# A change to a kernel

A Trainium2 kernel in Tile. Each change is traced through the code before it is run; then its result is given, and at the end why.

## The inputs

From the reference program:

~~~python
D_MODEL = 1024
BATCH = 1
SEQ = 1024
DEPTH = 1
MLA_HEADS = 8
MLA_Q_LORA = 256
MLA_KV_LORA = 128
MLA_NOPE_DIM = 64
MLA_ROPE_DIM = 32
MLA_V_DIM = 64
ROPE_THETA = 10000.0
Q_BLOCK = 128
SC_DIM = 256
SC_WIDTH = 3
SSD_HEADS = 4
SSD_HEAD_DIM = 64
SSD_GROUPS = 2
SSD_STATE = 128
SSD_CONV_WIDTH = 4
SSD_CHUNK = 128
FFN_DIM = 2816
FFN_CONV_WIDTH = 3
NORM_EPS = 1e-6
MLA_QK_DIM = MLA_NOPE_DIM + MLA_ROPE_DIM
MLA_OUT = MLA_HEADS * MLA_V_DIM
SSD_DIM = SSD_HEADS * SSD_HEAD_DIM
SSD_CONV_DIM = SSD_DIM + 2 * SSD_GROUPS * SSD_STATE
SSD_IN = SSD_DIM + SSD_CONV_DIM + SSD_HEADS
IN_WIDTHS = (MLA_Q_LORA, MLA_KV_LORA, MLA_ROPE_DIM, SC_DIM, SC_DIM, SC_DIM, SSD_IN)
IN_SPLITS = tuple(int(v) for v in np.cumsum(IN_WIDTHS)[:-1])
D_IN = sum(IN_WIDTHS)
D_MIX = MLA_OUT + SC_DIM + SSD_DIM
kernel_name = "hybrid_mla_shortconv_ssd_convffn"
~~~

The reference program's inputs, by name, type and shape:

~~~text
x: float32 [1, 1024, 1024]
positions: int32 [1, 1024]
norm_mix_pre: float32 [1, 1024]
norm_mix_post: float32 [1, 1024]
norm_ffn_pre: float32 [1, 1024]
norm_ffn_post: float32 [1, 1024]
w_in: float32 [1, 1024, 2212]
mla_q_norm: float32 [1, 256]
mla_w_q_up: float32 [1, 256, 768]
mla_kv_norm: float32 [1, 128]
mla_w_kv_up: float32 [1, 128, 1024]
sc_conv_w: float32 [1, 3, 256]
ssd_conv_w: float32 [1, 4, 768]
ssd_conv_b: float32 [1, 768]
ssd_dt_bias: float32 [1, 4]
ssd_a_log: float32 [1, 4]
ssd_d: float32 [1, 4]
ssd_norm: float32 [1, 256]
w_out: float32 [1, 1024, 1024]
ffn_w_up: float32 [1, 1024, 5632]
ffn_conv_w: float32 [1, 3, 5632]
ffn_conv_b: float32 [1, 5632]
ffn_w_down: float32 [1, 2816, 1024]
~~~

## The kernel

This version passes the check below. Parts that the changes do not touch are left out, as marked.

~~~python
import math
from contextlib import ExitStack
import concourse.bass as bass
import concourse.tile as tile
from concourse import mybir
from concourse._compat import with_exitstack
F32 = mybir.dt.float32
F32R = mybir.dt.float32r
BF16 = mybir.dt.bfloat16
I32 = mybir.dt.int32
AF = mybir.ActivationFunctionType
ALU = mybir.AluOpType
PSUM = bass.MemoryType.PSUM
DRAM = bass.MemoryType.DRAM
D = 1024
T = 1024
H = 8
NOPE = 64
ROPE = 32
QK = NOPE + ROPE
VD = 64
FFN = 2816
EPS = 1e-6
SCALE = QK ** -0.5
NEG = -1e30
KD = D // 128
NT = T // 128
NJ = FFN // 128
NQ = 420
_COLS = {}
# ... lines 31 to 35 left out
NCP = _n
@with_exitstack
def trunk(ctx: ExitStack, tc: tile.TileContext, x, xt, pos, cp, cst, amask, gains, wqkv, win, wqn, wqr, wkn,
          wv, wout, wup, wdn, out):
    nc = tc.nc
    pe, act, dve, pool, sp = nc.tensor, nc.scalar, nc.vector, nc.gpsimd, nc.sync
    def newpool(stack, name, bufs=1, **kw):
        if kw.get("space") is not DRAM:
            kw.setdefault("reuse_waits", "tile")
        return stack.enter_context(tc.tile_pool(name=name, bufs=bufs, **kw))
# ... lines 46 to 49 left out
    cpt = const.tile([128, NCP], F32, name="cpt")
    ct = const.tile([128, 384], F32, name="ct")
    post = const.tile([128, NT], I32, name="post")
# ... lines 53 to 56 left out
    ones = const.tile([128, 2], F32, name="ones")
    dve.memset(ones, 1.0)
    def par(name, i=0, w=1):
        c = _COLS[name] + i
        return cpt[:, c:c + w]
    def load_raw(src, w=1024):
        if more and more[2] % 3 == 2:
            raw = more[0].tile([128, 1024], F32, name="xraw")
        else:
            raw = wst.tile([128, 1024], F32, name="raw", bufs=2)
        if more:
            more[2] += 1
        sp.dma_start(out=raw[:, 0:w], in_=src)
        return raw
    more = []
    def split_w(raw, w=1024, eng=None, behind=None):
        if more and more[1] % 4 == 3:
            hi = more[0].tile([128, 1024], F32R, name="xhi")
            lo = more[0].tile([128, 1024], F32R, name="xlo")
        else:
            hi = wst.tile([128, 1024], F32R, name="whi", bufs=3)
            lo = wst.tile([128, 1024], F32R, name="wlo", bufs=3)
# ... lines 79 to 81 left out
        if behind:
            tc.add_manual_dep(hi_.ins, behind.ins.name,
                              mybir.DependencyInfo(mybir.DependencyClass.Sync, mybir.DependencyReason.DATA),
                              reason="GpSimd keeps off while VectorE has short operations")
        (eng or pool).tensor_tensor(out=lo[:, 0:w], in0=raw[:, 0:w], in1=hi[:, 0:w].bitcast(F32), op=ALU.subtract)
        return hi, lo
    def load_w(src, w=1024):
        return split_w(load_raw(src, w), w)
    def mm3(ps, ah, al, bh, bl, start, stop):
        pe.matmul(ps, ah, bh, start=start, stop=False)
        pe.matmul(ps, ah, bl, start=False, stop=False)
        return pe.matmul(ps, al, bh, start=False, stop=stop)
    def rsqrt(sp_, v, n, tag, bufs=2):
        y = sp_.tile([128, n], F32, name=tag + "_y", bufs=bufs)
        t = sp_.tile([128, n], F32, name=tag + "_t", bufs=bufs)
# ... lines 97 to 106 left out
    def rsqrt_act(sp_, v, n, tag, bufs=2):
        y = sp_.tile([128, n], F32, name=tag + "_y", bufs=bufs)
        t = sp_.tile([128, n], F32, name=tag + "_t", bufs=bufs)
        act.activation(t, v, AF.Sqrt)
        dve.reciprocal(out=y, in_=t)
        dve.tensor_tensor(out=t, in0=y, in1=y, op=ALU.mult)
        dve.scalar_tensor_tensor(out=t, in0=t, scalar=-0.5, in1=v, op0=ALU.mult, op1=ALU.mult)
        dve.scalar_tensor_tensor(out=y, in0=t, scalar=1.5, in1=y, op0=ALU.add, op1=ALU.mult)
        return y
# ... lines 116 to 119 left out
    for i in range(4, 8):
        y[i] = yA.tile([128, T], F32, name=f"y{i}")
    acts = ExitStack()
    keep = newpool(acts, "keep")
    qkvT = [keep.tile([128, 2, T], F32R, name="a8", bufs=3) for _ in range(3)]
# ... lines 125 to 127 left out
    def bank(tag="sk"):
        return psA.tile([128, 512], F32, name=tag)
    ah = newpool(a, "ah", side="right")
    hh = ah.tile([128, KD, T], F32R, name="hh")
    hl = ah.tile([128, KD, T], F32R, name="hl")
    al = newpool(a, "al")
    rB = al.tile([128, T], F32, name="rB")
    cq_ss = al.tile([128, 2 * NT], F32, name="cq_ss")
    x_ss = al.tile([128, NT], F32, name="x_ss")
    crs = ExitStack()
    crp = newpool(crs, "crp")
    craw = crp.tile([128, NT, NQ], F32, name="craw")
    rope_d = dram.tile([32, T], F32, name="rope_d")
    krope_d = dram.tile([32, 2, T], F32, name="krope_d")
    qrope_d = dram.tile([2, 128, 2, T], F32, name="qrope_d")
    def mean_square(t):
        xk = st1.tile([128, D], F32, name="xk", bufs=4)
        junk = st1.tile([128, D], BF16, name="junk", bufs=1)
        sp.dma_start(out=xk, in_=x[t * 128:(t + 1) * 128, :])
        act.activation(junk, xk, AF.Square, accum_out=x_ss[:, t:t + 1])
    def angles():
        pf = al.tile([128, NT], F32, name="pf")
        dve.tensor_copy(pf, post)
        ang = al.tile([128, NT, 16], F32, name="ang")
# ... lines 152 to 154 left out
        nn = al.tile([128, NT, 16], F32, name="nn")
# ... lines 156 to 164 left out
        sc = al.tile([128, NT, 32], F32, name="sc")
        hs = al.tile([128, NT, 16], F32, name="hs")
# ... lines 167 to 171 left out
    with ExitStack() as g0:
# ... lines 173 to 175 left out
        zero = st.tile([128, 420], F32R, name="zero", bufs=1)
        dve.memset(zero.bitcast(F32), 0.0)
        for _ in range(10):
            pe.matmul(pq[NT - 1][:, 0:420], zero[:, 0:128], zero, start=True, stop=True)
        for k in range(KD):
            wr = st.tile([128, NQ], F32, name="wr", bufs=3)
            wh = st.tile([128, NQ], F32R, name="wh", bufs=3)
            wl = st.tile([128, NQ], F32R, name="wl", bufs=3)
            xr = st.tile([128, T], F32, name="xr", bufs=3)
# ... lines 185 to 213 left out
    def in_weights(src, behind=None, eng=None):
        return [v_.rearrange("p (k c) -> p k c", k=KD) for v_ in split_w(load_raw(src), eng=eng, behind=behind)]
    def in_half(hf, wh, wl, behind=None):
        ps = bank("bk")
        ts = slice(hf * 512, (hf + 1) * 512)
        for k in range(KD):
            if behind and k == 0:
                mm_ = pe.matmul(ps, wh[:, k, :], hh[:, k, ts], start=True, stop=False)
                tc.add_manual_dep(mm_.ins, behind.ins.name,
                                  mybir.DependencyInfo(mybir.DependencyClass.NoSync, mybir.DependencyReason.DATA),
# ... lines 224 to 232 left out
    if True:
        ms = small.tile([128, NT], F32, name="ms")
        dve.tensor_scalar(out=ms, in0=x_ss, scalar1=1.0 / D, scalar2=EPS, op0=ALU.mult, op1=ALU.add)
        rx = rsqrt(small, ms, NT, "rs")
    def col_to_rows(col, n, stack_pool, dst, tag):
        pt = bank()
        turned = pe.transpose(pt[0:n, 0:128], col, ident)
        sb = stack_pool.tile([n, 128], F32, name="c_sb")
        dr = dram.tile([n, 128], F32, name=tag + "_dr")
        dve.tensor_copy(sb, pt[0:n, 0:128])
        sp.dma_start(out=dr, in_=sb)
        sp.dma_start(out=dst, in_=dr.rearrange("a b -> (a b)").partition_broadcast(dst.shape[0]))
        return turned
    turned = col_to_rows(rx, NT, small, rB, "rx")
    first_tile = [first_half, in_half(1, *first_w, turned)]
    with ExitStack() as g2:
        st = newpool(g2, "st2")
        tb = st.tile([32, T], F32, name="tb")
# ... lines 251 to 256 left out
        jk = st.tile([128, 256], BF16, name="jk")
        jd = st.tile([128, 128], F32, name="jd")
# ... lines 259 to 263 left out
        v2 = st.tile([128, 2, NT], F32, name="v2")
        r2 = st.tile([128, NT], F32, name="r2")
# ... lines 266 to 292 left out
        kr = st.tile([128, NT, 32], F32, name="kr")
        ko = st.tile([128, NT, 32], F32, name="ko")
        kt = st.tile([128, NT, 16], F32, name="kt")
        dve.tensor_tensor(out=kr, in0=craw[:, :, 384:416], in1=rx.unsqueeze(2).broadcast_to([128, NT, 32]),
                          op=ALU.mult)
        lo, hi = slice(0, 16), slice(16, 32)
        for a_, b_, op in ((lo, hi, ALU.subtract), (hi, lo, ALU.add)):
            dve.tensor_tensor(out=ko[:, :, a_], in0=kr[:, :, a_], in1=sc[:, :, lo], op=ALU.mult)
            dve.tensor_tensor(out=kt, in0=kr[:, :, b_], in1=sc[:, :, hi], op=ALU.mult)
            dve.tensor_tensor(out=ko[:, :, a_], in0=ko[:, :, a_], in1=kt, op=op)
        ks = st.tile([32, 2, T], F32R, name="ks")
        for hf in range(2):
# ... lines 305 to 311 left out
        dtv = al.tile([128, NT, 4], F32, name="dtv")
# ... lines 313 to 317 left out
    xbc = [xp.tile([128, 2, T], F32, name=f"xbc{i}") for i in range(3)]
    def in_tile(src, behind=None, eng=None, pp=None):
        if not pp:
            w_ = in_weights(src, behind, eng)
            pp = [in_half(hf, *w_) for hf in range(2)]
        u = ut.tile([128, T], F32, name="u")
        for hf in range(2):
            ts = slice(hf * 512, (hf + 1) * 512)
            dve.tensor_tensor(out=u[:, ts], in0=pp[hf], in1=rB[:, ts], op=ALU.mult)
        return u
    def taps(dst, u, wname, i, width):
        for s in range(1, width):
            dve.scalar_tensor_tensor(out=dst[:, s:T], in0=u[:, 0:T - s], scalar=par(wname, i * width + width - 1 - s),
                                     in1=dst[:, s:T], op0=ALU.mult, op1=ALU.add)
    dve.tensor_tensor(out=dtv, in0=dtv, in1=par("dtb", 0, 4).unsqueeze(1).broadcast_to([128, NT, 4]), op=ALU.add)
    dtf = dtv.rearrange("p c h -> p (c h)")
    e = al.tile([128, 32], F32, name="e")
    s_ = al.tile([128, 32], F32, name="s_")
    s2 = al.tile([128, 32], F32, name="s2")
    po = al.tile([128, 32], F32, name="po")
# ... lines 338 to 350 left out
    av = al.tile([128, 4], F32, name="av")
    act.activation(av, par("alog", 0, 4), AF.Exp)
    adt = al.tile([128, NT, 4], F32, name="adt")
# ... lines 354 to 356 left out
    for i in range(6):
        u = in_tile(win[i], last_sq if i == 2 else None, dve if i == 1 else None, None if i else first_tile)
        if i == 1:
            tc.add_manual_dep(first_tr.ins, marks[2].ins.name,
                              mybir.DependencyInfo(mybir.DependencyClass.NoSync, mybir.DependencyReason.DATA),
                              reason="the norms of c_q and c_kv take that long")
        acc = ut.tile([128, T], F32, name="acc", bufs=1)
        act.activation(acc, u, AF.Identity, scale=par("sdw", i * 4 + 3), bias=par("sdb", i))
        taps(acc, u, "sdw", i, 4)
        if i == 3:
            pa = bank()
            pa_ = pe.matmul(pa[:, 0:32], triu, adf, start=True, stop=True)
            tc.add_manual_dep(pa_.ins, marks[-1].ins.name,
                              mybir.DependencyInfo(mybir.DependencyClass.NoSync, mybir.DependencyReason.DATA),
                              reason="the steps take that long")
            acs = al.tile([128, 32], F32, name="acs")
            dve.tensor_copy(acs, pa[:, 0:32])
            pa2 = bank()
            pe.matmul(pa2[0:32, 0:128], adf, triu, start=True, stop=True)
            acr = al.tile([32, 128], F32, name="acr")
            dve.tensor_copy(acr, pa2[0:32, 0:128])
            acs_d = dram.tile([NT, 4, 128], F32, name="acs_d")
# ... lines 379 to 383 left out
    with ExitStack() as g4:
        st = newpool(g4, "st4")
        tb = [st.tile([128, T], F32, name=f"tb{i}") for i in range(2)]
# ... lines 387 to 393 left out
        for hf in range(2):
# ... lines 395 to 400 left out
            for j in range(2):
                t1 = st.tile([128, 512], F32, name="t1", bufs=2)
                t2 = st.tile([128, 512], F32, name="t2", bufs=1)
                qr = st.tile([128, 2, 512], F32R, name="qr", bufs=2)
                dve.tensor_tensor(out=t1, in0=pp[j], in1=cosT[:, ts], op=ALU.mult)
                dve.tensor_tensor(out=t2, in0=pp[1 - j], in1=sinT[:, ts], op=ALU.mult)
                dve.tensor_tensor(out=t1, in0=t1, in1=t2, op=ALU.subtract if j == 0 else ALU.add)
                act.copy(qr[:, 0, :], t1)
                dve.tensor_tensor(out=qr[:, 1, :], in0=t1, in1=qr[:, 0, :].bitcast(F32), op=ALU.subtract)
                sp.dma_start(out=qrope_d[j, :, :, ts], in_=qr.bitcast(F32))
    ss = ExitStack()
# ... lines 412 to 415 left out
    vs = sd.tile([128, NT], F32, name="vs")
    sq = Bm
    def chunk_in(c):
        cs = slice(c * 128, (c + 1) * 128)
        aB = sd.tile([128, 4, 128], F32, name="aB", bufs=3)
        sp.dma_start(out=aB, in_=acs_d[c].rearrange("h l -> (h l)").partition_broadcast(128))
        dg = sd.tile([128, 4, 128], F32, name="dg", bufs=2)
# ... lines 423 to 432 left out
        xd = sd.tile([128, 4, 64], F32, name="xd", bufs=2)
# ... lines 434 to 436 left out
        if c < NT - 1:
            bt = sd.tile([128, 256], F32, name="bt", bufs=2)
            act.copy(bt, px[:, 256:512])
            xe = sd.tile([128, 4, 64], F32, name="xe", bufs=2)
            dve.tensor_tensor(out=xe, in0=xd, in1=dg[:, :, 127:128].broadcast_to([128, 4, 64]), op=ALU.mult)
        psc = bank()
        for g in range(2):
            scored = pe.matmul(psc[:, g * 128:(g + 1) * 128], Bm[:, g, cs], Cm[:, g, cs], start=True, stop=True)
        dve.tensor_tensor(out=dg.rearrange("p (g r) l -> p g r l", g=2),
                          in0=psc[:, 0:256].rearrange("p (g l) -> p g l", g=2).unsqueeze(2).broadcast_to(
# ... lines 447 to 450 left out
    for c in range(NT):
# ... lines 452 to 455 left out
        if c > 0:
            Cd = sd.tile([128, 4, 128], F32, name="Cd")
# ... lines 458 to 460 left out
        py = bank()
        for h in range(4):
            o = py[(h % 2) * 64:(h % 2) * 64 + 64, (h // 2) * 128:(h // 2) * 128 + 128]
            first_y = pe.matmul(o, xd[:, h, :], M[:, h, :], start=True, stop=c == 0)
            if h == 0 and c < NT - 1:
                tc.add_manual_dep(first_y.ins, ins[c + 1][-1].ins.name,
                                  mybir.DependencyInfo(mybir.DependencyClass.NoSync, mybir.DependencyReason.DATA),
                                  reason="the weights of the chunk's scores take that long")
            if c > 0:
                pe.matmul(o, prev[:, h, :], Cd[:, h, :], start=False, stop=True)
        if c < NT - 1:
            pst = bank()
            for g in range(2):
                pe.matmul(pst[:, g * 128:(g + 1) * 128], bt[:, g * 128:(g + 1) * 128],
                          xe[:, 2 * g:2 * g + 2, :].rearrange("p h q -> p (h q)"), start=True, stop=True)
            new = sd.tile([128, 4, 64], F32, name="prev", bufs=2)
            pv = pst[:, 0:256].rearrange("p (h q) -> p h q", h=4)
# ... lines 478 to 488 left out
    def mean_squares():
        dve.tensor_tensor(out=sq[:, 0, :], in0=sq[:, 0, :], in1=sq[:, 1, :], op=ALU.add)
        pm = bank()
        for c in range(NT):
            first_sum = pe.matmul(pm[:, 2 * c:2 * c + 2], sq[:, 0, c * 128:(c + 1) * 128], ones, start=True, stop=True)
            if c == 0:
                tc.add_manual_dep(first_sum.ins, marks[-1].ins.name,
# ... lines 496 to 500 left out
        col_to_rows(rs, NT, small, rB2 := sd.tile([128, T], F32, name="rB2"), "r2")
# ... lines 502 to 505 left out
    for i in range(2):
# ... lines 507 to 509 left out
        acc = ut.tile([128, T], F32, name="acc", bufs=1)
# ... lines 511 to 518 left out
    for i in range(4):
        y[i] = yB.tile([128, T], F32, name=f"y{i}")
# ... lines 521 to 524 left out
    def sbank(tag):
        return (pss if tag == "S" else psb).tile([128, 512], F32, name=tag, bufs={"po": 1, "pt": 3, "S": 4}[tag])
    vp = newpool(b, "vp")
    bk = newpool(b, "bk")
    KQ = [[bk.tile([QK + 32 * i, 2, T], F32R, name=f"{n}{i}") for n in "KQ"] for i in (1, 0)][::-1]
    Kt, Qt = zip(*KQ)
    def odd_rows():
        with tc.issue_after(wv_lo.ins):
            pool.memset(Kt[1][32:64].bitcast(F32), 0.0)
        sp.dma_start(out=Kt[1][0:ROPE].bitcast(F32), in_=krope_d)
    pool.memset(Qt[1][32:64].bitcast(F32), 0.0)
    rope0 = (NOPE, 0)
    mstrip = bk.tile([128, T], F32, name="mstrip")
    sp.dma_start(out=mstrip, in_=amask)
    sp.dma_start(out=Kt[0][NOPE:NOPE + ROPE].bitcast(F32), in_=krope_d)
    pdz = [[bk.tile([128, 512], F32R, name=f"pd{i}{j}") for j in range(2)] for i in range(2)]
    for i in range(2):
        for j in range(2):
            pool.memset(pdz[i][j][:, 0:128].bitcast(F32), 0.0)
    lsum = bk.tile([128, H, NT], F32, name="lsum")
    wvb = [bk.tile([128, 512], F32R, name=f"wv{i}") for i in range(2)]
    raw = load_raw(wv, 512)
    act.copy(wvb[0], raw[:, 0:512])
    wv_lo = pool.tensor_tensor(out=wvb[1], in0=raw[:, 0:512], in1=wvb[0].bitcast(F32), op=ALU.subtract)
    def values(q, V, g):
        t = 2 * g
        pv = sbank("pt")
        for u in range(2):
            ts = slice((t + u) * 128, (t + u + 1) * 128)
            ds = slice(q * 256, (q + 1) * 256)
            mm3(pv[:, u * 256:(u + 1) * 256], kvT[:, 0, ts], kvT[:, 1, ts], wvb[0][:, ds], wvb[1][:, ds], True,
                True)
        pvv = pv.rearrange("p (u h d) -> p u h d", u=2, h=4)
        act.copy(V[:, t:t + 2, :, 0:64], pvv)
        dve.tensor_tensor(out=V[:, t:t + 2, :, 64:128], in0=pvv, in1=V[:, t:t + 2, :, 0:64].bitcast(F32),
                          op=ALU.subtract)
# ... lines 561 to 566 left out
    def first_rows(K, hf, src):
        ts = slice(hf * 512, (hf + 1) * 512)
        act.copy(K[0:64, 0, ts], src[0:64, :])
        return dve.tensor_tensor(out=K[0:64, 1, ts], in0=src[0:64, :], in1=K[0:64, 0, ts].bitcast(F32),
                                 op=ALU.subtract)
    def project(pr):
        cs = slice(pr * 128, (pr + 1) * 128)
        kst = wk_.tile([128, T], F32, name="kst")
        qst = wk_.tile([128, T], F32, name="qst")
        rest = []
        for hf in range(2):
            ts = slice(hf * 512, (hf + 1) * 512)
            pk = sbank("S")
            mm3(pk, wkh[:, cs], wkl[:, cs], kvT[:, 0, ts], kvT[:, 1, ts], True, True)
            if pr:
                act.copy(kst[:, ts], pk)
# ... lines 583 to 585 left out
        for hf in range(2):
# ... lines 587 to 592 left out
            else:
                last = first_rows(Qt[0], hf, pq_)
                rest.append((qst, ts, pq_))
        for dst, ts, ps in rest:
            (dve.tensor_copy if dst is qst else act.copy)(dst[64:128, ts], ps[64:128, :])
        stage[pr] = kst, qst
        return None if pr else last
    def prepare(h):
# ... lines 601 to 603 left out
        K, Q = Kt[eo], Qt[eo]
        rows = slice(eo * 64, eo * 64 + 64)
        for dst, src in ((K, stage[pr][0]), (Q, stage[pr][1])) if h else ():
            pool.tensor_copy(dst[rows, 0, :], src[rows, :])
            last = pool.tensor_tensor(out=dst[rows, 1, :], in0=src[rows, :], in1=dst[rows, 0, :].bitcast(F32),
                                      op=ALU.subtract)
        for j in range(2):
# ... lines 611 to 613 left out
    def a8(own):
        return own.tile([128, 4, 512], F32R, name="a8", bufs=3 if own is keep else 11)
    ysp = {}
    def split_y(tp, kh, own, ks=range(4)):
        ts = slice(tp * 256, (tp + 1) * 256)
        if ks[0] == 0:
            ysp[tp, kh] = a8(own)
        w_ = ysp[tp, kh]
        for k in ks:
            act.copy(w_[:, k, 0:256], y[4 * kh + k][:, ts])
            dve.tensor_tensor(out=w_[:, k, 256:512], in0=y[4 * kh + k][:, ts], in1=w_[:, k, 0:256].bitcast(F32),
                              op=ALU.subtract)
    def scores(h, g):
        K, Q = Kt[h % 2], Qt[h % 2]
        P = []
        wide = g > 1
        m = wk_.tile([128, 2 + 2 * wide], F32, name=f"m{wide}", bufs=4)
        for jj in range(2):
# ... lines 632 to 634 left out
            p = wk_.tile([128, T], F32, name="P", bufs=7)
            first = n if n <= 512 else min(512, n - 256)
            for c, (c0, e_) in enumerate(((0, first), (first, n - first))[:1 + wide]):
                S = sbank("S")
                w = max(256, e_)
                last_score[0] = mm3(S[:, 0:w], Q[:, 0, qs], Q[:, 1, qs], K[:, 0, c0:c0 + w], K[:, 1, c0:c0 + w], True, True)
                last_red[0] = dve.tensor_tensor_reduce(out=p[:, c0:c0 + e_], in0=S[:, 0:e_],
                                                       in1=mstrip[:, T - n + c0:T - n + c0 + e_], scale=-SCALE,
# ... lines 643 to 652 left out
    def transposed(P, g, kk):
# ... lines 654 to 662 left out
        else:
            pth = wk_.tile([128, 512], F32R, name="pth", bufs=2)
            ptl = wk_.tile([128, 512], F32R, name="ptl", bufs=2)
# ... lines 666 to 675 left out
    def weighted(h, g, kk, V, pth, ptl, parts):
        last = orders[h == H - 1].index(g) % 2
        if not last and kk == 0:
            po[0] = sbank("S" if (h, g) == (H - 1, 3) else "po")
        o = po[0][:, (g % 2) * 256:(g % 2 + 1) * 256]
        for z, (kb, c0) in enumerate(parts):
            pe.matmul(o, V[:, kb, h % 4, :], pth[:, c0:c0 + 256], start=kk == 0 and z == 0, stop=False)
            pe.matmul(o, V[:, kb, h % 4, :], ptl[:, c0:c0 + 256], start=False, stop=kk == g and z == 1)
        if last and kk == g:
            pr, eo = divmod(h, 2)
            G = g // 2
            tmp = wk_.tile([64, 512], F32, name="tmp")
            act.copy(tmp, po[0][64:128, :])
            dve.tensor_tensor(out=y[pr][eo * 64:eo * 64 + 64, G * 512:(G + 1) * 512], in0=po[0][0:64, :], in1=tmp,
                              op=ALU.add)
            if eo and G == (h < H - 1):
                normalise(pr)
    def normalise(pr):
        li = wk_.tile([128, 2 * NT], F32, name="li")
        dve.reciprocal(out=li, in_=lsum[:, 2 * pr:2 * pr + 2, :].rearrange("p a b -> p (a b)"))
        pt = sbank("pt")
        pe.transpose(pt[0:16, 0:128], li, ident)
        lr = wk_.tile([16, 128], F32, name="lr")
        dve.tensor_copy(lr, pt[0:16, 0:128])
        ld = dram.tile([2, T], F32, name="ld", bufs=2)
        rows_out[0] = sp.dma_start(out=ld.rearrange("a (j q) -> (a j) q", q=128), in_=lr)
        lB = wk_.tile([128, T], F32, name="lB")
        for eo in range(2):
            spread[0] = sp.dma_start(out=lB[eo * 64:(eo + 1) * 64, :], in_=ld[eo].partition_broadcast(64))
        dve.tensor_tensor(out=y[pr], in0=y[pr], in1=lB, op=ALU.mult)
    wk = {}
    cnt = [0]
    rows_out = [None]
    po, last_exp, spread, last_score, last_red = [None], [None], [None], [None], [None]
    queue = []
    def drain(n):
        while len(queue) > n:
            weighted(*queue.pop(0))
    def out_part(po_, t, k, wh, wl, ki):
        w_ = ysp[t // 2, k // 4][:, k % 4, :]
        c0 = (t % 2) * 128
        for dh in range(2):
            ds = slice(dh * 512, (dh + 1) * 512)
            mm_ = mm3(po_[dh], w_[:, c0:c0 + 128], w_[:, 256 + c0:384 + c0], wh[:, ds], wl[:, ds], ki == 0, ki == 7)
        return mm_
    LATE = [(6, 2), (6, 3), (7, 3), (7, 2)]
    prepared = prepare(0)
    odd_rows()
    orders = (0, 1, 2, 3), (3, 2, 1, 0)
    steps = [(h, g) for h in range(H) for g in orders[h == H - 1]]
    ahead = [scores(*steps[i]) for i in range(1)]
    for i, (h, g) in enumerate(steps):
        if i % 4 == 0:
            if h % 4 == 0:
                drain(0)
                V = vp.tile([128, NT, 4, 128], F32R, name="V")
                for g_ in range(3):
                    values(h // 4, V, g_)
                with tc.issue_after(last_score[0].ins):
                    for g_ in range(3, 4):
                        values(h // 4, V, g_)
            if h + 1 < H:
                prepared = prepare(h + 1)
        if i + 1 < len(steps):
            ahead.append(scores(*steps[i + 1]))
        P = ahead.pop(0)
        if i + 1 == len(steps):
            raw = [load_raw(wout[k]) for k in (4, 5)]
            with tc.issue_after(prepared.ins):
                for k in (4, 5):
                    wk[k] = split_w(raw[k - 4])
            po_first = [sbank("S"), sbank("S")]
            out_part(po_first, 0, 4, *wk[4], 0)
        for kk in range(g + 1):
            queue.append((h, g, kk, V, *transposed(P, g, kk)))
            drain(2)
        if (h, g) in LATE:
            n_ = LATE.index((h, g))
            with tc.issue_after(last_red[0].ins):
                split_y(n_ // 2 * 2, 1, keep, (0, 1) if n_ % 2 == 0 else (2, 3))
    drain(0)
    b.close()
    ac = newpool(acts, "ac", bufs=11)
    more.extend((newpool(acts, "wx"), 2, 0))
    psc = newpool(cpool, "psc", space=PSUM)
    ncb = 3
    def cbank():
        nonlocal ncb
        ncb = (ncb + 1) % 6
        return psc.tile([128, 512], F32, name="cb", bufs=2) if ncb < 2 else pss.tile([128, 512], F32, name="S", bufs=4)
    x2_st = {}
    cw = ExitStack()
    with tc.issue_after(rows_out[0].ins), tc.issue_after(last_exp[0].ins):
        wk[6] = split_w(load_raw(wout[6]), eng=dve)
    with tc.issue_after(spread[0].ins):
        wk[7] = split_w(load_raw(wout[7]), eng=dve)
    split_y(0, 0, keep)
    split_y(2, 0, ac)
    korder = ((4, 5, 6, 7, 0, 1, 2, 3), (1, 2, 3, 0, 7, 6, 5, 4), (6, 5, 4, 7, 0, 1, 2, 3))
    def out_weights(g):
        r = {k: wk[k] for k in korder[g][:3 if g else 4]}
        for k in korder[g][len(r):]:
            r[k] = split_w(load_raw(wout[k]), eng=dve if k % 2 or not g else pool)
        wk.clear()
        wk.update(r)
        return r
    def out_products(g, grp, ws, hook=None):
        po = [po_first if t == 0 else [cbank(), cbank()] for t in grp]
        for ki, k in enumerate(korder[g]):
            for i, t in enumerate(grp):
                if (ki, t) == (0, 0):
                    continue
                mm_ = out_part(po[i], t, k, *ws[k], ki)
                if hook and (ki, i) == (6, 0):
                    with tc.issue_after(mm_.ins):
                        hook()
        return po
    grps = ((0, 1, 4), (5, 2, 3), (6, 7))
    with tc.issue_after(spread[0].ins), tc.issue_after(last_exp[0].ins):
        ws = out_weights(0)
    po = out_products(0, grps[0], ws)
    for tp, kh in ((1, 0), (3, 0), (1, 1), (3, 1)):
        split_y(tp, kh, ac)
    ypool_s.close()
    rs_ = ExitStack()
    cmr = newpool(rs_, "cmr", side="right")
    cxk = newpool(rs_, "cxk", side="right")
    cgp = newpool(rs_, "cgp", side="right")
    gpost = cgp.tile([128, D], F32, name="gpost")
    sp.dma_start(out=gpost, in_=gains[0].partition_broadcast(128))
    cwk = newpool(cw, "cwk")
    gpre = cwk.tile([128, D], F32, name="gpre")
    sp.dma_start(out=gpre, in_=gains[1].partition_broadcast(128))
    ops = {"11": [a8(ac), a8(ac)], "21": [a8(ac), a8(ac)]}
    hrow = [None] * NT
    H0, H1 = slice(0, 512), slice(512, 1024)
    def put(nm, src, t):
        if nm not in ops:
            own = {"T2": (keep, keep), "22": (keep, ac)}.get(nm, (ac, ac))
            ops[nm] = [a8(o_) for o_ in own]
        ts = slice((t % 4) * 128, (t % 4 + 1) * 128)
        pt = psc.tile([128, 512], F32, name="tp", bufs=2)
        for q in range(4):
            pe.transpose(pt[:, q * 128:(q + 1) * 128], src[:, q * 128:(q + 1) * 128], ident)
        hA, hB = ops[nm]
        ptv = pt.rearrange("p (k t) -> p k t", k=4)
        act.copy(hA[:, :, ts], ptv)
        dve.tensor_tensor(out=hB[:, :, ts], in0=ptv, in1=hA[:, :, ts].bitcast(F32), op=ALU.subtract)
    def sum_put(nm, t, eng, late=False):
        h0, h1 = hrow[t - 4], hrow[t]
        if nm == "22":
            put(nm, h1[:, H1], t)
            return
        if nm == "T1":
            dst, a_, b_ = h1[:, H0], h1[:, H0], h0[:, H0]
        elif nm == "T2":
            dst, a_, b_ = h1[:, H0], h1[:, H1], h1[:, H0]
        elif nm == "T3":
            dst, a_, b_ = h0[:, H0], h1[:, H0], h0[:, H0]
        else:
            dst = cwk.tile([128, 512], F32, name="t4", bufs=2) if t < 6 else h0[:, H1]
            a_, b_ = h0[:, H1], h1[:, H0]
        eng.tensor_tensor(out=dst, in0=a_, in1=b_, op=ALU.subtract)
        if late:
            return dst
        put(nm, dst, t)
    def load_x(grp):
        r = []
        for t in grp:
            for dh in range(2):
                xk = cxk.tile([128, 512], F32, name="xk", bufs=5)
                act.dma_start(out=xk, in_=x[t * 128:(t + 1) * 128, dh * 512:(dh + 1) * 512])
                r.append(xk)
        return r
    def norms(grp, po, xks):
        jk = cwk.tile([128, 512], BF16, name="jk2")
        n = len(grp)
        def mean(ss):
            v = cwk.tile([128, 3], F32, name="v1", bufs=2)
            dve.tensor_tensor(out=v[:, 0:n], in0=ss[:, 0:n, 0], in1=ss[:, 0:n, 1], op=ALU.add)
            dve.tensor_scalar(out=v[:, 0:n], in0=v[:, 0:n], scalar1=1.0 / D, scalar2=EPS, op0=ALU.mult, op1=ALU.add)
            return rsqrt_act(cwk, v[:, 0:n], n, f"rn{n}")
        ss1 = cwk.tile([128, 3, 2], F32, name="ss1", bufs=2)
        ss2 = cwk.tile([128, 3, 2], F32, name="ss2", bufs=2)
        for i, t in enumerate(grp):
            if t in (0, 4, 6, 7):
                m = cwk.tile([128, D], F32, name="mxa", bufs=2)
            elif t in (1, 5):
                m = cmr.tile([128, D], F32, name="mxb", bufs=2)
            else:
                m = cwk.tile([128, D], F32, name="mxc", bufs=2)
            hrow[t] = m
            for dh in range(2):
                ds = slice(dh * 512, (dh + 1) * 512)
                act.activation(jk, po[i][dh], AF.Square, accum_out=ss1[:, i, dh:dh + 1])
                dve.tensor_tensor(out=m[:, ds], in0=po[i][dh], in1=gpost[:, ds], op=ALU.mult)
        r1 = mean(ss1)
        for i, t in enumerate(grp):
            m = hrow[t]
            for dh in range(2):
                ds = slice(dh * 512, (dh + 1) * 512)
                dve.scalar_tensor_tensor(out=m[:, ds], in0=m[:, ds], scalar=r1[:, i:i + 1], in1=xks[2 * i + dh],
                                         op0=ALU.mult, op1=ALU.add)
                act.activation(jk, m[:, ds], AF.Square, accum_out=ss2[:, i, dh:dh + 1])
            x2_st[t] = act.dma_start(out=out[t * 128:(t + 1) * 128, :], in_=m)
        r2 = mean(ss2)
        rows = [(c_, t) for c_ in (H0, H1) for t in grp]
        for c_, t in rows:
            m, i = hrow[t][:, c_], grp.index(t)
            dve.scalar_tensor_tensor(out=m, in0=m, scalar=r2[:, i:i + 1], in1=gpre[:, c_], op0=ALU.mult, op1=ALU.mult)
        def puts():
            for c_, t in rows:
                if t < 4:
                    put("11" if c_ is H0 else "21", hrow[t][:, c_], t)
        return puts
    xks = load_x(grps[0])
    ws = out_weights(1)
    puts = norms(grps[0], po, xks)
    t1 = sum_put("T1", 4, pool, True)
    def first_puts():
        puts()
        put("T1", t1, 4)
        sum_put("T2", 4, pool)
    po = out_products(1, grps[1], ws, first_puts)
    xks = load_x(grps[1])
    ws = out_weights(2)
    sum_put("22", 4, None)
    sum_put("T3", 4, pool)
    t4 = sum_put("T4", 4, pool, True)
    norms(grps[1], po, xks)()
    sum_put("T1", 5, dve)
    sum_put("T2", 5, dve)
    sum_put("22", 5, None)
    sum_put("T3", 5, dve)
    t5 = sum_put("T4", 5, dve, True)
    po = out_products(2, grps[2], ws)
    xks = load_x(grps[2])
    g_d = dram.tile([NJ, 128, T], F32, name="g_d")
    NE = 3
    fr = ExitStack()
    def half(w, c):
        return [v_[:, c].rearrange("p (k c) -> p k c", k=4) for v_ in w]
    def first_weights(j, rg):
        ta = split_w(rg)
        return {"11": half(ta, H0), "12": half(ta, H1)}
    wts = [first_weights(j, load_raw(wup[j])) for j in range(NE)]
    norms(grps[2], po, xks)()
    rs_.close()
    fa = newpool(fr, "fa", side="right")
    fu = newpool(fr, "fu", side="right")
    def raws(j):
        ru = load_raw(wup[NJ + j])
        return load_raw(wup[j]), ru
    def sab_raws(j):
        own = [(fa, fa), (None, None), (fa, None)][j]
        r = []
        for pl, src, w in zip(own, (wup[j], wup[NJ + j]), (512, 1024)):
            if pl:
                r.append(pl.tile([128, 1024], F32, name="cg", bufs=2))
                sp.dma_start(out=r[-1][:, 0:w], in_=src[:, 0:w])
            else:
                r.append(load_raw(src[:, 0:w], w))
        return r
    def wide_split():
        if more[1] % 4 == 3:
            r = more[0].tile([128, 1024], F32R, name="xhi"), more[0].tile([128, 1024], F32R, name="xlo")
        else:
            r = wst.tile([128, 1024], F32R, name="whi", bufs=3), wst.tile([128, 1024], F32R, name="wlo", bufs=3)
        more[1] += 1
        return r
    def half_split():
        return (ft.tile([128, 512], F32R, name="hh_", bufs=2), ft.tile([128, 512], F32R, name="hl_", bufs=2))
    def low(eng, lo, src, hi):
        eng.tensor_tensor(out=lo, in0=src, in1=hi.bitcast(F32), op=ALU.subtract)
    def ew(eng, dst, a_, b_, op):
        eng.tensor_tensor(out=dst, in0=a_, in1=b_, op=op)
    SUB, ADD = ALU.subtract, ALU.add
    def sab_weights(w, rg, ru, eng):
        ew(eng, ru[:, H0], ru[:, H0], ru[:, H1], ADD)
        ew(eng, ru[:, H1], ru[:, H0], rg[:, H0], SUB)
        tb = split_w(ru, eng=dve)
        w.update({"S1": half(tb, H0), "S2": half(tb, H1)})
    def scd_weights(w, rg, ru):
        eng = dve
        ew(dve, rg[:, H1], rg[:, H1], ru[:, H1], SUB)
        ew(dve, ru[:, H0], rg[:, H0], ru[:, H0], SUB)
        ew(dve, rg[:, H1], rg[:, H1], ru[:, H0], ADD)
        d_ = half_split()
        act.copy(d_[0], rg[:, H1])
        low(eng, d_[1], rg[:, H1], d_[0])
        c_ = split_w(ru, eng=eng)
        w.update({"S3": half(c_, H0), "22": half(c_, H1), "S4": half(d_, H0)})
    def product(ps, a_, b_, w, start, c=slice(0, 512)):
        wh, wl = w[a_]
        hA, hB = ops[b_]
        for k in range(4):
            for i, (l_, r_) in enumerate(((wh, hA), (wh, hB), (wl, hA))):
                pe.matmul(ps[:, c], l_[:, k, :], r_[:, k, c], start=start and k == 0 and i == 0,
                          stop=k == 3 and i == 2, skip_group_check=not start or c.stop - c.start < 512)
    def conv(dst, i, u):
        act.activation(dst, u, AF.Identity, scale=par("fcw", i * 3 + 2), bias=par("fcb", i))
        taps(dst, u, "fcw", i, 3)
    def pair_first(j, w):
        ug = fu.tile([128, T], F32, name="ug", bufs=3)
        b_ = cbank()
        product(b_, "11", "11", w, True)
        act.copy(ug[:, H0], b_)
        a_ = cbank()
        product(a_, "12", "21", w, True)
        ew(dve, ug[:, H0], a_, ug[:, H0], ADD)
        return ug, b_
    def pair_s4(w, ug, b_, c_, uu):
        product(c_, "S4", "22", w, False)
        ew(dve, ug[:, H1], c_, ug[:, H1], ADD)
        product(b_, "S3", "T3", w, False)
        ew(dve, uu[:, H1], b_, uu[:, H1], ADD)
    def gated(j, ug, uu, cg, cu):
        if j < NJ - 2:
            ew(dve, uu, cg, cu, ALU.mult)
            sp.dma_start(out=g_d[j], in_=uu)
        else:
            ew(dve, ug, cg, cu, ALU.mult)
            late_g.append((j, ug))
    late_g = []
    fst = [pair_first(j, wts[j]) for j in range(NE)]
    for j in range(NE):
        sab_weights(wts[j], *sab_raws(j), dve)
    for nm in ("T1", "T2", "22", "T3", "T4"):
        if nm == "T4":
            put("T4", t4, 4)
            put("T4", t5, 5)
        for t in (6, 7):
            sum_put(nm, t, dve)
    cb_ = []
    for c in (slice(0, 256), slice(256, 512)):
        if c.start:
            cw.close()
            fs = ExitStack()
            ft = newpool(fs, "ft")
        for j in range(NE):
            if c.start == 0:
                cb_.append(cbank())
            product(cb_[j], "S1", "T1", wts[j], c.start == 0, c)
        for j in range(NE):
            ug, b_ = fst[j]
            product(b_, "S2", "T2", wts[j], False, c)
            act.copy(ug[:, 512 + c.start:512 + c.stop], b_[:, c])
    class Pair:
        pass
    cu_ = []
    for j in range(NE):
        uu = ft.tile([128, T], F32, name="uu", bufs=3)
        act.copy(uu[:, H1], cb_[j])
        cu_.append((cb_[j], uu))
    def identity(dst, i, u):
        act.activation(dst, u, AF.Identity, scale=par("fcw", i * 3 + 2), bias=par("fcb", i))
    for j in range(NE):
        scd_weights(wts[j], *raws(j))
        pair_s4(wts[j], *fst[j], *cu_[j])
        if j:
            q = Pair()
            q.ug, q.b, _, q.uu = *fst[j - 1], *cu_[j - 1]
            product(q.b, "22", "T4", wts[j - 1], False)
            q.cg = fa.tile([128, T], F32, name="cg", bufs=2)
            conv(q.cg, j - 1, q.ug)
            act.activation(q.cg, q.cg, AF.Silu)
            if j == 1:
                act.copy(q.uu[:, H0], q.b)
                q.cu = ft.tile([128, T], F32, name="cu")
# ... lines 1045 to 1052 left out
    def begin(n, td, tc_, ta, s1w):
        n.ug = fu.tile([128, T], F32, name="ug", bufs=3)
        n.w = {"11": half(ta, H0), "12": half(ta, H1), "S1": half(s1w, H0), "S2": half(td, H0),
               "S4": half(td, H1), "S3": half(tc_, H0), "22": half(tc_, H1)}
        n.b = cbank()
        product(n.b, "11", "11", n.w, True)
        act.copy(n.ug[:, H0], n.b)
    def second(n):
        n.c = cbank()
        n.uu = ft.tile([128, T], F32, name="uu", bufs=3)
        product(n.c, "S1", "T1", n.w, True)
        act.copy(n.uu[:, H1], n.c)
    n = Pair()
    ta = wide_split()
    act.copy(ta[0], rg)
    s1 = ft.tile([128, 512], F32, name="s1")
# ... lines 1069 to 1084 left out
    cu = ft.tile([128, T], F32, name="cu")
    identity(cu, NJ + 1, prev.uu)
    p.cg = fa.tile([128, T], F32, name="cg", bufs=2)
# ... lines 1088 to 1091 left out
    a_ = psc.tile([128, 512], F32, name="tp", bufs=2)
    product(a_, "12", "21", n.w, True)
    rg, ru = rg_n, load_raw(wup[NJ + NE + 1])
    taps(cu, prev.uu, "fcw", NJ + 1, 3)
# ... lines 1096 to 1098 left out
    for j in range(NE, NJ):
# ... lines 1100 to 1103 left out
        act.copy(prev.uu[:, H0], prev.b)
        if a_ is not None:
            ew(dve, p.ug[:, H0], a_, p.ug[:, H0], ADD)
        if more_:
            s1 = ft.tile([128, 512], F32, name="s1")
# ... lines 1109 to 1115 left out
        cu = ft.tile([128, T], F32, name="cu")
        identity(cu, NJ + j - 1, prev.uu)
        product(p.b, "S2", "T2", p.w, False)
        act.copy(p.ug[:, H1], p.b)
        if more_:
# ... lines 1121 to 1124 left out
        if final_:
            p.c = cbank()
            p.uu = fu.tile([128, T], F32, name="ug", bufs=3)
            product(p.c, "S1", "T1", p.w, True)
            act.copy(p.uu[:, H1], p.c)
            product(p.b, "S3", "T3", p.w, False)
# ... lines 1131 to 1135 left out
        if more_:
            p.cg = fa.tile([128, T], F32, name="cg", bufs=2)
# ... lines 1138 to 1150 left out
            if j < NJ - 2:
                second(n)
                a_ = psc.tile([128, 512], F32, name="tp", bufs=2)
            else:
                a_ = cbank()
            product(a_, "12", "21", n.w, True)
            if j < NJ - 2:
                rg, ru = raws(j + 2)
# ... lines 1159 to 1161 left out
    cgs = [fa.tile([128, T], F32, name="cg", bufs=2) for _ in range(2)]
# ... lines 1163 to 1173 left out
    acc = [ab.tile([128, D], F32, name=f"acc{t}") for t in range(NT)]
    X = {}
    def load_x(i, p_):
        x_ = X[i, p_] = xp[i].tile([128, 1024], F32, name=f"x{i}")
        r_, c_ = 2 * p_ + (i in (2, 4)), H1 if i > 2 else H0
        sp.dma_start(out=x_[:, H0], in_=g_d[r_][:, c_])
        return sp.dma_start(out=x_[:, H1], in_=wdn[r_][:, H0 if i < 3 else H1])
    def store_late():
        j, g = late_g.pop(0)
        return sp.dma_start(out=g_d[j], in_=g)
    nsplit = 0
    def slot(where=None):
        nonlocal nsplit
        if isinstance(where, tuple):
            return [xp[i].tile([128, 1024], F32, name=f"x{i}").bitcast(F32R) for i in where]
        i = nsplit % 6 if where is None else where
        nsplit += where is None
        if i < 3:
            return wst.tile([128, 1024], F32R, name="whi", bufs=3), wst.tile([128, 1024], F32R, name="wlo", bufs=3)
        pl = dka if i < 5 else dkb
        return pl.tile([128, 1024], F32R, name="oh"), pl.tile([128, 1024], F32R, name="ol")
    def split(src, where=None):
        o = slot(where)
        act.copy(o[0], src)
        low(dve, o[1], src, o[0])
        return o
    O = {}
    def load_next(i, p_):
        if p_ in chunks[0]:
            load_x(i, p_ + n0)
            if p_ == chunks[0][-1] and p_ + 1 + n0 in chunks[1]:
                load_x(i, p_ + 1 + n0)
    def s1t1(p_):
        y_ = X["s", p_] = wst.tile([128, 1024], F32, name="raw", bufs=2)
        ew(dve, y_[:, H0], X[3, p_][:, H0], X[4, p_][:, H0], ADD)
        ew(dve, y_[:, H1], X[3, p_][:, H1], X[1, p_][:, H1], SUB)
    def s3t3(p_):
        ew(dve, X[3, p_][:, H0], X[1, p_][:, H0], X[3, p_][:, H0], SUB)
        ew(dve, X[3, p_][:, H1], X[4, p_][:, H1], X[3, p_][:, H1], SUB)
    def s2t2(p_):
        ew(dve, X[1, p_][:, H0], X[4, p_][:, H0], X[3, p_][:, H0], SUB)
        ew(dve, X[1, p_][:, H1], X[1, p_][:, H1], X[3, p_][:, H1], ADD)
    def s4t4(p_):
        ew(dve, X[2, p_], X[2, p_], X[1, p_], SUB)
        load_next(1, p_)
    SRC = {"P2": ((2, 0), (2, 0)), "P1": ((1, 0), (1, 0)), "P5": (("s", 1), ("s", 1)), "P6": ((1, 1), (1, 1)),
           "P7": ((3, 1), (3, 1)), "P3": ((2, 1), (4, 0)), "P4": ((4, 0), (2, 1))}
    SUMS = {"P5": s1t1, "P7": s3t3, "P6": s2t2, "P3": s4t4}
    def tok(ps, t, ol, or_, start, stop, more_):
        ts = slice(t * 128, (t + 1) * 128)
        for i, (l_, r_) in enumerate(((ol[0], or_[0]), (ol[0], or_[1]), (ol[1], or_[0]))):
            pe.matmul(ps[t], l_[:, ts], r_[:, H1], start=start and i == 0, stop=stop and i == 2,
                      skip_group_check=more_)
# ... lines 1227 to 1247 left out
    LEAD = 4
    before = {}
    def do(k, f, *a_):
        before.setdefault(max(k, 0), []).append((f, a_))
    for ci, ch in enumerate(chunks):
        k0 = at["P2", ch[0]]
# ... lines 1254 to 1271 left out
    def prepare_to(k):
        nonlocal nu
        while nu < len(units) and units[nu][1] <= k + (LEAD if nu < z_ else 6 if nu < z_ + 12 else 3):
            (i, v, p_), k_ = units[nu]
            O[i, v, p_] = split(X[i, p_], places.get(nu))
            nu += 1
            if (i, v) in ((2, 1), (3, 1), (4, 0)):
                load_next(i, p_)
    def gather(ps, t, row, c, copy):
        dst = acc[row + t][:, c]
        if copy:
            act.copy(dst, ps[t])
        else:
            ew(dve, dst, ps[t], dst, ADD)
    FULL = slice(0, 1024)
    def squares(t, c):
        jk = fin.tile([128, 512], BF16, name="fjk")
        act.activation(jk, acc[t][:, c], AF.Square, accum_out=ssd_[:, t, c is H1:(c is H1) + 1])
    def scales(t, n=1):
        v = fin.tile([128, 4], F32, name="fv", bufs=2)[:, 0:n]
        ew(dve, v, ssd_[:, t:t + n, 0], ssd_[:, t:t + n, 1], ADD)
        dve.tensor_scalar(out=v, in0=v, scalar1=1.0 / D, scalar2=EPS, op0=ALU.mult, op1=ALU.add)
        return rsqrt_act(fin, v, n, f"fr{n}")
    def after_x2(t, d_):
        tc.add_manual_dep(d_.ins, x2_st[t].ins.name,
                          mybir.DependencyInfo(mybir.DependencyClass.Sync, mybir.DependencyReason.DATA),
                          reason="the residual's rows lie in the output")
    def finish(t, r, *cs):
        for c in cs:
            dve.scalar_tensor_tensor(out=acc[t][:, c], in0=acc[t][:, c], scalar=r, in1=gfin[:, c], op0=ALU.mult,
                                     op1=ALU.mult)
            after_x2(t, pool.dma_start(out=out[t * 128:(t + 1) * 128, c], in_=acc[t][:, c], accum_op=ALU.add))
    prepare_to(-2)
    act.copy(last[2][:, H0], b_last)
# ... lines 1306 to 1309 left out
    def ready(k):
        for f, a_ in before.get(k, ()):
            f(*a_)
        prepare_to(k)
    def EARLY(ci, q_, stop):
        return stop and q_ in ("P1", "P7")
    for k, (bk_, q_, p_) in enumerate(steps):
# ... lines 1317 to 1323 left out
        if first:
            pool_ = psb_ if bk_ == "b" else psc_
            bank[bk_] = [pool_.tile([128, 512], F32, name="p" + bk_) for _ in range(4)]
# ... lines 1327 to 1340 left out
        if not ci and q_ == "P4" and p_ == ch[0]:
# ... lines 1342 to 1346 left out
            gfin = fin.tile([128, D], F32, name="gfin")
            sp.dma_start(out=gfin, in_=gains[2].partition_broadcast(128))
            ssd_ = fin.tile([128, NT, 2], F32, name="ssd")
# ... lines 1350 to 1363 left out
    x7 = fin.tile([128, D], F32, name="x7")
    after_x2(7, sp.dma_start(out=x7, in_=out[7 * 128:8 * 128, :]))
    g7 = fin.tile([128, D], F32, name="g7")
    tiny = fin.tile([128, 24], F32, name="tiny")
# ... lines 1368 to 1371 left out
    ends = ps[3], psc_.tile([128, 512], F32, name="pc")
    g6 = fin.tile([128, D], F32, name="g6")
# ... lines 1374 to 1377 left out
    def root(c, base, ss):
        v, y_, t_ = (tiny[:, c + i:c + i + 1] for i in range(3))
        act.activation(t_, ss, AF.Sqrt, scale=1.0 / D, bias=base)
        dve.scalar_tensor_tensor(out=v, in0=ss, scalar=1.0 / D, in1=base, op0=ALU.mult, op1=ALU.add)
        dve.reciprocal(out=y_, in_=t_)
        dve.scalar_tensor_tensor(out=t_, in0=y_, scalar=v, in1=y_, op0=ALU.mult, op1=ALU.mult)
        return y_, t_
    for t in range(3):
        for p_ in ch:
            tok(ps, t, O[4, 0, p_], O[2, 1, p_], False, p_ == ch[-1], True)
        gather(ps, t, 4, H0, False)
        squares(4 + t, H0)
# ... lines 1390 to 1396 left out
        else:
            act.activation(g6, g6, AF.Copy, scale=y_)
            after_x2(6, pool.dma_start(out=out[6 * 128:7 * 128, :], in_=g6, accum_op=ALU.add))
    base, v1 = v0[:, 3:4], tiny[:, 18:19]
    for i, c in enumerate(halves):
# ... lines 1402 to 1410 left out
        jk = fin.tile([128, 512], BF16, name="fjk")
# ... lines 1412 to 1420 left out
_INS = ("x", "xt", "pos", "cp", "cst", "amask", "gains", "wqkv", "win", "wqn", "wqr", "wkn", "wv", "wout",
        "wup", "wdn")
def _layout(i):
    import numpy as np
    f = np.float32
    L = {}
# ... lines 1427 to 1430 left out
    cp = np.zeros((128, NCP), f)
    def put(name, arr, at=0):
        c = _COLS[name] + at
        cp[:, c:c + arr.shape[1]] = arr
    def cols(v):
        return np.asarray(v).reshape(-1, 128).T
    put("gmix", cols(i["norm_mix_pre"][0]))
    for name, key, n, w in (("scw", "sc_conv_w", 2, 3), ("sdw", "ssd_conv_w", 6, 4), ("fcw", "ffn_conv_w", 44, 3)):
        put(name, np.asarray(i[key])[0].reshape(w, n, 128).transpose(2, 1, 0).reshape(128, n * w))
    put("sdb", cols(i["ssd_conv_b"][0]))
    put("fcb", cols(i["ffn_conv_b"][0]))
    put("qn", cols(i["mla_q_norm"][0]))
    put("kvn", cols(i["mla_kv_norm"][0]))
    put("sdn", cols(i["ssd_norm"][0]))
    put("dsk", cols(np.repeat(np.asarray(i["ssd_d"])[0], 64)))
    put("dtb", np.broadcast_to(np.asarray(i["ssd_dt_bias"])[0], (128, 4)))
    put("alog", np.broadcast_to(np.asarray(i["ssd_a_log"])[0], (128, 4)))
    inv = (1.0 / (10000.0 ** (np.arange(0, ROPE, 2, dtype=np.float64) / ROPE))).astype(f)
    put("invf", np.broadcast_to(inv, (128, 16)))
    L["cp"] = cp
    r = np.arange(128)
# ... lines 1452 to 1458 left out
    def ctile(m):
        k = m.shape[0] // 128
        return m.reshape(k, 128, m.shape[1]).transpose(1, 0, 2).reshape(128, k * m.shape[1])
# ... lines 1462 to 1477 left out
def kernel(**inputs):
    import concourse.bacc as _bacc
    from concourse.bass_utils import run_bass_kernel_spmd as _run
    arrays = _layout(inputs)
    nc = _bacc.Bacc("TRN2", target_bir_lowering=False, num_devices=1)
    args = [nc.dram_tensor("in_" + k, v.shape, mybir.dt.from_np(v.dtype), kind="ExternalInput").ap()
            for k, v in arrays.items()]
    o = nc.dram_tensor("out_0", (T, D), F32, kind="ExternalOutput").ap()
    with tile.TileContext(nc) as tc:
        trunk(tc, *args, o)
    r = _run(nc, [{"in_" + k: v for k, v in arrays.items()}], core_ids=[0])
    return r.results[0]["out_0"].reshape(1, T, D)
~~~

## The check

Each version is built for the chip and then run in the instruction-level simulator with its race detector on. The run must end, and the outputs must be finite and agree with the reference within bounds. A version can fail by a data race, a semaphore race, a deadlock, NaN or inf, wrong values, a read of memory that it has not written, or a refusal by the build. The simulator fills memory that was never written with NaN and refuses most reads of bytes that still belong to an earlier tile. Tile gives a tile its slot at its first write; tiles of one tag take their slots in the order in which the code first writes them, while other ready work may be reordered; a deadlock over slots is found when the kernel is built.

## Change 1, to the kernel above

~~~diff
--- before.py
+++ after.py
@@ -821,6 +821,7 @@
         ptv = pt.rearrange("p (k t) -> p k t", k=4)
         act.copy(hA[:, :, ts], ptv)
         dve.tensor_tensor(out=hB[:, :, ts], in0=ptv, in1=hA[:, :, ts].bitcast(F32), op=ALU.subtract)
+    t2s = {}
     def sum_put(nm, t, eng, late=False):
         h0, h1 = hrow[t - 4], hrow[t]
         if nm == "22":
@@ -829,12 +830,13 @@
         if nm == "T1":
             dst, a_, b_ = h1[:, H0], h1[:, H0], h0[:, H0]
         elif nm == "T2":
-            dst, a_, b_ = h1[:, H0], h1[:, H1], h1[:, H0]
+            t2s[t] = cwk.tile([128, 512], F32, name="t4", bufs=2) if t == 4 else h1[:, H0]
+            dst, a_, b_ = t2s[t], h1[:, H1], h1[:, H0]
         elif nm == "T3":
-            dst, a_, b_ = h0[:, H0], h1[:, H0], h0[:, H0]
+            dst, a_, b_ = h0[:, H0], t2s[t], h0[:, H0]
         else:
             dst = cwk.tile([128, 512], F32, name="t4", bufs=2) if t < 6 else h0[:, H1]
-            a_, b_ = h0[:, H1], h1[:, H0]
+            a_, b_ = h0[:, H1], t2s[t]
         eng.tensor_tensor(out=dst, in0=a_, in1=b_, op=ALU.subtract)
         if late:
             return dst
@@ -891,11 +893,11 @@
     xks = load_x(grps[0])
     ws = out_weights(1)
     puts = norms(grps[0], po, xks)
-    t1 = sum_put("T1", 4, pool, True)
+    t1, t2 = (sum_put(nm, 4, pool, True) for nm in ("T1", "T2"))
     def first_puts():
         puts()
         put("T1", t1, 4)
-        sum_put("T2", 4, pool)
+        put("T2", t2, 4)
     po = out_products(1, grps[1], ws, first_puts)
     xks = load_x(grps[1])
     ws = out_weights(2)
~~~

### Trace

1. The diff, hunk by hunk.
 - Hunk 1: a Python dict `t2s`, defined beside `put` and before `sum_put`.
 - Hunk 2: the T2 branch chooses its destination, a `cwk` tile of tag `t4` (bufs=2) for t=4 and `h1[:, H0]` otherwise. T3 and T4 take `t2s[t]` in place of `h1[:, H0]`.
 - Hunk 3: T2 for t=4 is computed on GpSimd straight after T1, before `out_products(1, ...)`. The hook now calls only `put("T2", t2, 4)`. No PSUM tag, bank or hand-written wait changes.

2. Values for t=4, with h0=`hrow[0]` and h1=`hrow[4]`. Write a0,b0 for h0's halves and a1,b1 for h1's. T1 writes `h1[:, H0]` = a1-a0. T2 then reads `a_`=b1 and `b_`=`h1[:, H0]`=a1-a0, giving b1-a1+a0 in the new tile. The old code formed the same value, but in place. The generator runs T1 before T2, so the read-after-write on `h1[:, H0]` is traced in the right order.

3. Does the early T2 damage T1 before its transpose? The old in-place T2 had to follow `put("T1", t1, 4)`. The new destination is separate, so `h1[:, H0]` still holds a1-a0 when the hook transposes it. No later line writes that half of `hrow[4]`. This closes on the changed `dst`.

4. T3 for t=4: `h0[:, H0]` = T2-a0 with T2 from `t2s[4]`. Its write to `h0[:, H0]` comes after `puts()`, which transposes `hrow[0][:, H0]` for "11", and after T1's read. T4: `h0[:, H1]`-`t2s[4]` = b0-T2. Both would be wrong had they kept reading `h1[:, H0]`, now T1; the diff redirects both.

5. Other trips. t=5: `sum_put("T2", 5, dve)` stores `hrow[5][:, H0]` in `t2s[5]`, then T3 and T4 read it. t=6,7: the loop order "T1","T2","22","T3","T4" sets `t2s[6]` and `t2s[7]` two names before the first read. Each is the same slice as before. No key is read unset, and "22" still reads `h1[:, H1]`, which nobody overwrites.

6. Slots of tag `t4`: how many tiles now? Three: t2, then `t4`, then `t5`; for t=6,7 T4 uses `h0[:, H1]`. In order of first write, t2 takes slot 0 and `t4` takes slot 1. `t4` stays live until `put("T4", t4, 4)` in the late loop. `t5` therefore needs slot 0. The accessors of t2 are its write, the four transposes in `put("T2", t2, 4)`, the T3 subtraction and the T4 subtraction for t=4. All are written before `t5 = sum_put("T4", 5, dve, True)`. The T4 operation itself holds both slots, reading 0 and writing 1, which two buffers allow.

7. Can the wait for slot 0 form a cycle? VectorE's `t5` waits for GpSimd's T4 for t=4 and for TensorE's T2 transposes. The transposes sit in the hook at `(ki, i) == (6, 0)` of `out_products(1)`. The results of that call are already needed by `norms(grps[1], po, xks)`, ahead of `t5`. GpSimd's T3 waits for the "11" transposes, in the same hook. Its even-k splits of `out_weights(2)` wait for weights consumed by the products of `out_products(2)`. None of them needs `t5` or the later T4 puts. Body lines of `split_w` are partly left out, but its printed slots and engines are unchanged.

8. Slots of `mxa` (bufs=2): tiles 6 and 7 reuse those of 0 and 4. The last reads of `hrow[0]` and `hrow[4]` (T3, T4, "22") are before `norms(grps[2], ...)`, and `t2s[4]` is not a view of `hrow[4]`, so no late access keeps it alive.

9. Moving T2 out of `tc.issue_after(mm_.ins)`: that block adds edges only on TensorE, the engine of `mm_`, so a GpSimd subtraction lost no edge. The transposes stay inside. T2 needs the scaled `h1[:, H1]`, written by the `rows` loop of `norms` before it.

10. GpSimd after GpSimd: T2 reads what T1 just wrote. The Trainium skill's GPSIMD engine reference warns of stale bytes when a different core wrote the partitions; here each core keeps its own 16 partitions, and Tile orders the overlap. All operands are SBUF fp32 [128,512] starting at partition 0, legal for GpSimd and for `pe.transpose`.

11. Names and space: `put` slices `src[:, q * 128:...]`, which the tile allows as it does for `t4`. `first_puts` runs inside `out_products` before `t2` could be rebound. The tag's size and bufs are unchanged, so no bytes are added. `cwk` is closed only after the T4 puts.

12. Weighing: no fault was found. The riskiest access is `t5`'s first write into the slot of t2, closed by T3 and T4 for t=4 being written before it and depending on nothing later. The forecast is a pass, with a small remainder for a scheduling cycle in the slots.

Verdict before the run: it passes the check (chance of passing: 90 in 100).

### Result

The version passed the check. It also gave the right result on a Trainium2 chip.

## Why change 1 passed

A near version was refused by the build:

~~~text
ValueError: Not enough space for pool "cwk" with 27.4375 kb per partition, max_allocated=0 in MemoryType.SB. There was 26.375 kb per partition left
  Pool allocated at kernel.py:45
  line 1489, in kernel: trunk(tc, *args, o)
~~~

From that version to this one:

~~~diff
--- before.py
+++ after.py
@@ -831,5 +831,5 @@
             dst, a_, b_ = h1[:, H0], h1[:, H0], h0[:, H0]
         elif nm == "T2":
-            t2s[t] = cwk.tile([128, 512], F32, name="t2") if t == 4 else h1[:, H0]
+            t2s[t] = cwk.tile([128, 512], F32, name="t4", bufs=2) if t == 4 else h1[:, H0]
             dst, a_, b_ = t2s[t], h1[:, H1], h1[:, H0]
         elif nm == "T3":
~~~

The place most likely to break is the extra tile that lets T2 for t=4 run early. In this version it is `cwk.tile([128, 512], F32, name="t4", bufs=2)`, which adds no tag. One such tile takes 2 KiB per partition. The near version gave it a tag of its own, `name="t2"`, and the build message reports 27.4375 kb for `cwk` against 26.375 kb left. Removing 2 KiB gives 25.4375 kb, which fits with 0.9375 kb to spare. The printed tiles agree: `gpre` 4, `t4` 4, `mxa` 8, `mxc` 8 and `jk2` 1 KiB, plus 448 bytes of small padded tiles.

Sharing is sound because the two slots serve three tiles in turn: T2 of t=4, T4 of t=4, T4 of t=5. The third reuses the first slot. The T2 tile's readers are `put("T2", t2, 4)`, `sum_put("T3", 4, pool)` and the T4 subtraction for t=4, all written before `t5 = sum_put("T4", 5, dve, True)` and none depending on it. The values hold because T3 and T4 read `t2s[t]`, while `h1[:, H0]` keeps T1 until its transpose. The slot rule comes from Tile and the code; the space limit comes from the message.

The trace in hindsight. The forecast was right. Step 6 decided it by following the three `t4` tiles through two slots, with steps 7 and 11 closing the cycle and the space. No step that bears on the result is false; step 1's words that the hook "now calls only" the T2 put hold for T2 alone, since the hook still calls `puts()` and `put("T1", t1, 4)`. Step 11 states that "no bytes are added", which is the point the near version broke, but it did not form the pool's total or see how narrow the room was: 0.9375 kb. The result settles the doubt kept in step 12 about a cycle over slots, since the build found none. Step 7 leaned on `split_w`, which is partly left out. The chip run gave the right result, so steps 2 to 5 on the values stand there too.

To carry over. When a change lets a result live in a tile of its own, compare a new tag's bytes with the room left in the pool. If an existing tag is shared instead, list its tiles in order of first write and check that each slot's last reader comes before the next tile's write and does not depend on it.
